# Two-layer network: chunked recurrent mixing, convolution branch, key-routed experts

A Trainium2 kernel in Tile, and a series of changes to it. Each change is traced through the code, then its result is given.

Each of the two layers normalises and modulates the activations, projects them with `float32r` matmuls split into `hi` and `lo` parts, mixes over time by a chunked recurrence beside a convolution branch, and ends in a routed expert stage. The work of the mixing stage is cut into generators that `job` registers and `step` advances, and the listed `needs` of a job are run to their end before its first step. `chain(g)` carries two head pairs through eight chunks: TensorE forms chunk products in PSUM tiles of tags `wp0` and `wp1`, VectorE masks them into `WT`, and `times_w`, `times_s` and the `sa` products update the state `S` and the output `oY`. Operands of each chunk are spilled to DRAM by `front` and loaded back on the sync queue by `load(c)`. PSUM and SBUF tiles share slots by tag, and the semaphores between engines follow from the tracked reads and writes of each tile.

## The inputs

The reference program's inputs, by name, type and shape:

~~~text
x: float32 [1, 256, 1024]
c: float32 [1, 1024]
ctx: float32 [1, 256, 1024]
c_ctx: float32 [1024]
ada_w: float32 [2, 1024, 6144]
ada_b: float32 [2, 6144]
norm1_g: float32 [2, 1024]
norm2_g: float32 [2, 1024]
w_in: float32 [2, 1024, 7584]
shift_mu: float32 [2, 2, 3488]
w0: float32 [2, 2, 1024]
w2: float32 [2, 2, 64, 1024]
a0: float32 [2, 2, 1024]
a2: float32 [2, 2, 64, 1024]
g2: float32 [2, 160, 1024]
k_k: float32 [2, 1024]
k_a: float32 [2, 1024]
r_k: float32 [2, 16, 64]
lnx_g: float32 [2, 1024]
lnx_b: float32 [2, 1024]
w_oA: float32 [2, 1024, 1024]
conv_w: float32 [2, 31, 1024]
cnorm_g: float32 [2, 1024]
cnorm_b: float32 [2, 1024]
w_oB: float32 [2, 1024, 1024]
gate_b: float32 [2, 2048]
w_out: float32 [2, 1024, 1024]
w_q: float32 [2, 1024, 2048]
sub_keys: float32 [2, 8, 2, 128, 128]
peer_u: float32 [2, 16384, 1024]
peer_v: float32 [2, 16384, 1024]
final_g: float32 [1024]
~~~

## The kernel

This version passes the check below. Parts that the changes do not touch are left out, as marked.

~~~python
from contextlib import ExitStack
import numpy as np
import concourse.bass as bass
import concourse.tile as tile
from concourse import mybir
from concourse._compat import with_exitstack
F32 = mybir.dt.float32
FR = mybir.dt.float32r
U32 = mybir.dt.uint32
I32 = mybir.dt.int32
AF = mybir.ActivationFunctionType
OP = mybir.AluOpType
AX = mybir.AxisListType
PSUM = bass.MemoryType.PSUM
DRAM = bass.MemoryType.DRAM
P = 128
D = 1024
KT = 8
SEQ = 256
HEAD = 64
CH = 64
NKEY = 128
NH = 8
TOPK = 16
NEG = -3.0e38
DECAY = float(np.exp(-0.5))
VEC = {}
# ... lines 28 to 34 left out
NVEC = _o
CST = {}
# ... lines 37 to 41 left out
NCST = _o
SEGS = [16, 8, 5, 4, 3, 2, 2, 2]
NCAND = sum(SEGS) + 8
def constants():
    c = np.zeros((P, NCST), np.float32)
    def put(name, a):
        o, n = CST[name]
        c[: a.shape[0], o:o + n] = a.reshape(a.shape[0], n)
# ... lines 50 to 60 left out
    put("iota", np.tile(np.arange(P, dtype=np.float32), (P, 1)))
    put("rst", np.tile((np.arange(256) % CH != 0).astype(np.float32), (P, 1)))
    return c
W_VEC, W_SMALL, W_LORA, W_RMS, W_TRI, W_MRG = 0.3, 0.15, 0.5, 0.5, 1.2, 0.11
FRONT, LEAD, DENSE = 0.94, 1.0, 8.0
LN0, LN1, OUT0, OUT1 = 7.8, 8.3, 8.4, 9.2
MU = 16
KY = 4
ADA_PE = 8
KRB, BKB = 3, 4
ADA_EARLY = 8
GATHER = (128, 0)
@with_exitstack
def body(ctx: ExitStack, tc: tile.TileContext, I, out):
# ... lines 75 to 77 left out
    const = ctx.enter_context(tc.tile_pool(name="const", bufs=1))
    wst = ctx.enter_context(tc.tile_pool(name="wst", bufs=2))
    dram = ctx.enter_context(tc.tile_pool(name="dram", bufs=1, space=DRAM))
    cst = const.tile([P, NCST], F32, name="cst")
    def C(name):
        o, n = CST[name]
        return cst[:, o:o + n]
    ident, bdones, maskw, maska, maskd, maskq, maskb, iota, rst = (C(n) for n in (
        "ident", "bdones", "maskw", "maska", "maskd", "maskq", "maskb", "iota", "rst"))
    heads = (slice(0, 64), slice(64, 128))
    ones = const.tile([P, P], F32, name="ones")
    dve.memset(ones, 1.0)
    eps = const.tile([P, 3], F32, name="eps")
# ... lines 91 to 94 left out
    def new_x(src, sl=slice(0, 512)):
        xp = xs.enter_context(tc.tile_pool(name="xp", bufs=1, side="right"))
        x = xp.tile([P, KT, 512], F32, name="X")
        for k in range(KT):
            sp.dma_start(x[:, k, sl], src[:, k, sl])
        return x, xp.tile([P, 512], F32, name="RS")
    xsrc = I["x"]
    def f32(a):
        return a.bitcast(F32)
    def split(src, hi, lo, eng=None):
        if eng is dve:
            dve.tensor_copy(hi, src)
        else:
            act.copy(hi, src)
        dve.tensor_sub(lo, src, f32(hi))
    HK = KT // 2
    def split_w(src, n=P, pool_w=wst):
        hi = pool_w.tile([P, KT, P], FR, tag="whi", name="whi")
        lo = pool_w.tile([P, KT, P], FR, tag="wlo", name="wlo")
        split(src, hi[:, :, :n], lo[:, :, :n])
        return hi, lo
    def load_w(src, pool_w=wst):
        raw = wst.tile([P, KT, P], F32, tag="wraw", name="wraw", bufs=2)
        sp.dma_start(raw, src)
        return split_w(raw, pool_w=pool_w)
    def dense(ps, w, x, start=True, stop=True, kt=KT):
        (wh, wl), (xh, xl) = w, x
        for k in range(kt):
            mm(ps, wh(k), xh(k), start=start and k == 0, stop=False)
            mm(ps, wh(k), xl(k), start=False, stop=False)
            mm(ps, wl(k), xh(k), start=False, stop=stop and k == kt - 1)
    def wk(w, n=P):
        hi, lo = w
        return (lambda k: hi[:, k, :n]), (lambda k: lo[:, k, :n])
    def xk(x, sl):
        hi, lo = x
        return (lambda k: hi[:, k, sl]), (lambda k: lo[:, k, sl])
    def seqs(ap):
        return ap.rearrange("p (s t) -> p s t", t=SEQ)
    def vec_of(t):
        def V(name, i=0, n=1):
            o, _ = VEC[name]
            return t[:, o + i:o + i + n]
        return V
    LAYER = []
    for l in range(2):
        vec0 = const.tile([P, 56], F32, tag="vec0", name="vec0", bufs=2)
        if l == 0:
            sp.dma_start(vec0, I["vec"][l, :, 0:56])
        mod = const.tile([P, 48, 2], F32, tag="mod", name="mod", bufs=2)
        AB = const.tile([P, 2, KT, 2], F32, tag="AB", name="AB", bufs=2)
        LAYER.append((vec0, vec_of(vec0), mod, AB))
    def ada_start(pool_s):
        sil = pool_s.tile([P, 2, D], F32, tag="sil", name="sil")
        sp.dma_start(sil, I["c"][None].to_broadcast([P, 2, D]))
        act.activation(sil, sil, AF.Silu)
        return sil
    def ada(l, nt, sil, pool_s, pool_w=wst, wtag="wraw", wbufs=2):
        _, V, mod, _ = LAYER[l]
        s0 = 0 if l == 0 or nt < 16 else 1
        raw = pool_w.tile([P, KT, P], F32, tag=wtag, name="adaraw", bufs=wbufs).rearrange("p k n -> p (k n)")
        sp.dma_start(raw, I["ada_w"][l, nt])
        for s in range(s0, 2):
            scr = pool_s.tile([P, D], F32, tag="ascr", name="ascr")
            dve.scalar_tensor_tensor(scr, raw, 1.0, sil[s] if isinstance(sil, list) else sil[:, s], op0=OP.mult, op1=OP.mult, accum_out=mod[:, nt, s:s + 1])
        dve.tensor_tensor(mod[:, nt, s0:2], mod[:, nt, s0:2], V("ada_b", nt).to_broadcast([P, 2 - s0]), op=OP.add)
    def mod_scale(l, i, ks=slice(0, KT)):
        _, V, mod, AB = LAYER[l]
        g, s = (("norm1_g", 1), ("norm2_g", 4))[i]
        if i:
            V = vec_of(vec)
        s0 = l * i
        n = ks.stop - ks.start
        dve.scalar_tensor_tensor(AB[:, i, ks, s0:], mod[:, s * 8 + ks.start:s * 8 + ks.stop, s0:], 1.0,
                                 V(g, ks.start, n).unsqueeze(2).to_broadcast([P, n, 2 - s0]), op0=OP.add, op1=OP.mult)
    def sum_sq(ps, sq, k, sl):
        act.activation(sq, X[:, k, sl], AF.Square)
        mm(ps, ones, sq, start=k == 0, stop=k == KT - 1)
        if k == KT - 1:
            rs = RS[:, :sl.stop - sl.start]
            act.activation(rs, ps, AF.Sqrt, bias=eps[:, 0:1], scale=1.0 / D)
            dve.reciprocal(rs, rs)
    for l in range(2):
# ... lines 178 to 182 left out
        EN = em.stop - em.start
        def norm_mod(tmp, sl, which, hi, lo, before=lambda k: None):
            n = sl.stop - sl.start
            for k in range(KT):
                before(k)
                t = tmp.tile([P, 512], F32, tag="nt", name="nt")
                dve.tensor_tensor(t[:, :n], X[:, k, sl], RS[:, :n], op=OP.mult)
                for s in range(sl.start // SEQ, sl.stop // SEQ):
                    o = s * SEQ - sl.start
                    act.activation(t[:, o:o + SEQ], t[:, o:o + SEQ], AF.Identity,
                                   bias=mod[:, which * 24 + k, s:s + 1], scale=AB[:, which, k, s:s + 1])
                split(t[:, :n], hi[:, k, :n], lo[:, k, :n])
        ogd = dram.tile([P, KT, 512], F32, tag="ogd", name="ogd")
        cvd = dram.tile([P, KT, 512], F32, tag="cvd", name="cvd")
        gtd = dram.tile([P, 16, 512], F32, tag="gtd", name="gtd")
        g1d = dram.tile([P, 2, 512], F32, tag="g1d", name="g1d")
        hstk = ctx.enter_context(ExitStack())
        hp = hstk.enter_context(tc.tile_pool(name="hp", bufs=1))
        hhi = hp.tile([P, KT, 512], FR, tag="hi", name="hhi")
        hlo = hp.tile([P, KT, 512], FR, tag="lo", name="hlo")
        with tc.tile_pool(name="ps1", bufs=2, space=PSUM) as ps1, tc.tile_pool(name="t1", bufs=2) as t1:
            if l == 0:
                sT = t1.tile([P, KT, 2], F32, name="sT")
# ... lines 206 to 208 left out
                def before(k):
                    for nt in (k, 8 + k):
# ... lines 211 to 213 left out
                        raw = t1.tile([P, KT, P], F32, tag="araw", name="adar", bufs=8)
                        sp.dma_start(raw, I["ada_w"][0, nt].rearrange("p (k n) -> p k n", k=KT))
                        ps = ps1.tile([P, 2], F32, tag="ap", name="ap")
# ... lines 217 to 221 left out
                X, RS = new_x(I["x"])
                sp.dma_start(cst, I["cst"])
                sp.dma_start(LAYER[1][0], I["vec"][1, :, 0:56])
                ssq = ps1.tile([P, 512], F32, tag="mm", name="ssq")
                for k in range(KT):
                    sq = t1.tile([P, 512], F32, tag="sq", name="sq")
# ... lines 228 to 231 left out
        vec = const.tile([P, NVEC], F32, tag="vec", name="vec")
        sp.dma_start(vec, I["vec"][l])
        V = vec_of(vec)
        c0 = const.tile([P, 28], F32, tag="c0", name="c0")
        dve.tensor_tensor(c0, V("mu0", 0, 28), V("mu1", 0, 28), op=OP.add)
        dve.tensor_scalar(c0, c0, -1.0, 1.0, op0=OP.mult, op1=OP.add)
        oka = const.tile([P, 8], F32, tag="oka", name="oka")
        dve.tensor_scalar(oka, V("k_a", 0, 8), -1.0, 1.0, op0=OP.mult, op1=OP.add)
        h = (hhi, hlo)
        if l:
            xsrc = dram.tile([P, KT, 512], F32, name="xd")
            sp.dma_start(xsrc[:, :, lat], X[:, :, lat])
        xs.close()
        with tc.tile_pool(name="psR", bufs=1, space=PSUM) as pr, tc.tile_pool(name="rw", bufs=1) as rw:
            Tn = rw.tile([P, 16, 16], F32, name="Tn")
# ... lines 247 to 249 left out
            for i in range(2):
                tt = rw.tile([P, 16, 64], F32, name=f"TT{i}")
                pool.memset(tt, 0.0)
                TTs.append(tt)
            def proj(nt, sl, tag="mm"):
                n = sl.stop - sl.start
                w = load_w(I["w_main"][l, nt])
                ps = pr.tile([P, 512], F32, tag=tag, name="pj", bufs=2)
                dense(ps[:, :n], wk(w), xk(h, sl))
                return ps
            def shift(ps, col, n, o, np_=P):
                act.activation(o[:np_, :n], ps[:np_, :n], AF.Copy, scale=c0[:np_, col:col + 1])
                os, pv = seqs(o[:np_, :n]), seqs(ps[:np_, :n])
                dve.scalar_tensor_tensor(os[:, :, 1:], pv[:, :, :SEQ - 1], V("mu0", col)[:np_], os[:, :, 1:],
                                         op0=OP.mult, op1=OP.add)
                dve.scalar_tensor_tensor(os[:, :, :SEQ - 1], pv[:, :, 1:], V("mu1", col)[:np_], os[:, :, :SEQ - 1],
                                         op0=OP.mult, op1=OP.add)
            VS = []
            for i in range(4):
                vt = rw.tile([P, 2, 2, P], F32, name=f"VS{i}")
                pool.memset(vt, 0.0)
                VS.append(vt)
            WT = []
            for i in range(2):
                wt = rw.tile([P, 2, 4, 2, 64], F32, name=f"WT{i}")
                pool.memset(wt, 0.0)
                WT.append(wt)
            def tmp(name, n=512):
                return rw.tile([P, 512], F32, tag="tmp", name=name, bufs=6)
            wa = {}
            for nt, nm in ((24, "w"), (25, "a")):
# ... lines 281 to 285 left out
                xs2 = [rw.tile([P, 512], FR, name=f"{nm}x{d}") for d in range(2)]
# ... lines 287 to 289 left out
            def dense_g(nt, sl, out):
                return dense_w(load_w(I["w_main"][l, nt]), sl, out)
            def dense_w(w, sl, out, m=P, x=h):
                n = sl.stop - sl.start
                (wh, wl), (xh, xl) = wk(w, m), xk(x, sl)
                ps = pr.tile([P, 512], F32, tag="dn", name="dn", bufs=2)
                for k in range(KT):
                    mm(ps[:m, :n], wh(k), xh(k), start=k == 0, stop=False)
                    mm(ps[:m, :n], wh(k), xl(k), start=False, stop=False)
                    mm(ps[:m, :n], wl(k), xh(k), start=False, stop=k == KT - 1)
                    if k % KY == KY - 1 and k < KT - 1:
                        yield
                out.append(ps)
            def conv(j):
                padc = rw.tile([P, 286], F32, tag="padc", name="padc")
                acc = rw.tile([P, 512], F32, tag="tx", name="acc")
                ux = rw.tile([P, SEQ], F32, tag="ux", name="ux")
                sg = rw.tile([P, 512], F32, tag="to", name="csg")
# ... lines 308 to 320 left out
            CV = {}
# ... lines 322 to 340 left out
            def gate(i):
                ps = []
                yield from dense_g(42 + i, em, ps)
                o = rw.tile([P, 512], F32, tag="gt", name="gt")
                act.activation(o[:, :EN], ps[0][:, :EN], AF.Sigmoid, bias=V("gate_b", i))
                act.dma_start(gtd[:, i, em], o[:, :EN])
                yield
            def lora_g(i):
                n = (128, 32)[i]
                raw = wst.tile([P, KT, P], F32, tag="wraw", name="wraw", bufs=2)
# ... lines 351 to 353 left out
                o = rw.tile([P, 512], F32, tag="gt", name="gz")
# ... lines 355 to 358 left out
            def conv_ln():
                cv = []
                for i in range(4):
                    c_ = rw.tile([P, 8, 2, CH], F32, tag=("KR", "BK")[i == 3], name="cln", bufs=(KRB, BKB)[i == 3]).rearrange("p a b t -> p (a b t)")
# ... lines 363 to 365 left out
                def total(parts, out):
                    a = rw.tile([P, 8, 2, CH], F32, tag="BK", name="cls", bufs=BKB).rearrange("p a b t -> p (a b t)")
# ... lines 368 to 376 left out
                    ps = pr.tile([P, 512], F32, tag="dn", name="lnp", bufs=2)
# ... lines 378 to 390 left out
                def square(i):
                    q = rw.tile([P, 8, 2, CH], F32, tag="BK", name="clq", bufs=BKB).rearrange("p a b t -> p (a b t)")
                    q = q.rearrange("p (k t) -> p k t", k=2)
                    act.activation(q[:, :, em], cv[i][:, :, em], AF.Square)
                    return q
# ... lines 396 to 406 left out
            def conv_split():
                cv = CV.pop("out")
                chi = hp.tile([P, KT, 512], FR, tag="hi", name="chi")
                clo = hp.tile([P, KT, 512], FR, tag="lo", name="clo")
                CV["hl"] = (chi, clo)
                for k in range(KT):
                    split(cv[k // 2][:, k % 2, em], chi[:, k, :EN], clo[:, k, :EN])
                    yield
            def yb(n):
                g = tmp("gy")
                sp.dma_start(g[:, :EN], gtd[:, 8 + n, em])
                ps = []
                yield from dense_w(load_w(I["w_oB"][l, n]), slice(0, EN), ps, x=CV["hl"])
                dve.tensor_tensor(g[:, :EN], g[:, :EN], ps[0][:, :EN], op=OP.mult)
                pool.dma_start(gtd[:, 8 + n, em], g[:, :EN])
                yield
            def g2_load():
                g = CV["g"] = []
                for i, (r0, n) in enumerate(((0, 128), (128, 32))):
                    raw = wst.tile([P, KT, P], F32, tag="wraw", name="g2r", bufs=2).rearrange("p k n -> p (k n)")
                    sp.dma_start(raw[:n], I["g2"][l, r0:r0 + n])
                    wh, wl = (rw.tile([P, D], FR, tag="BK", name="g2" + x, bufs=BKB) for x in "hl")
# ... lines 429 to 432 left out
                    gh, gl = (rw.tile([P, 512], FR, tag=x, name="g1" + x, bufs=2) for x in "kr")
# ... lines 434 to 436 left out
            def gg(j):
                if j == 0:
                    CV["o"] = [hp.tile([P, KT, 512], FR, tag=x, name="o" + x) for x in ("hi", "lo")]
                og = tmp("og")
                sp.dma_start(og[:, :EN], ogd[:, j, em])
                ps = pr.tile([P, 512], F32, tag="dn", name="gp", bufs=2)
# ... lines 443 to 451 left out
            def ada_early():
                class pl:
                    @staticmethod
                    def tile(shape, dt, tag, name):
                        return rw.tile(shape, dt, tag="KR", name=name, bufs=KRB)
                sil = []
                for s in range(2):
                    t = pl.tile([P, D], F32, "KR", "sil")
# ... lines 460 to 466 left out
            PRJ = {}
            def project(j):
                res = []
                for nm, nt, sl, nb in (("k", 8 + j, full, 2), ("r", j, em, 2), ("v", 16 + j, full, 2)):
                    x = rw.tile([P, 512], F32, tag=nm, name=nm, bufs=nb)
                    ps = []
                    yield from dense_g(nt, sl, ps)
                    shift(ps[0], nt, sl.stop - sl.start, x[:, sl])
                    res.append(x)
                    yield
                PRJ[j] = res
            def lora(j, up):
                js = slice(j * P, j * P + P)
                for nm in ("w", "a"):
                    wr = rw.tile([P, 2, P], F32, tag="lw", name="lw", bufs=1)
                    for hs in heads:
                        pool.dma_start(wr[hs], I[nm + "2"][l, :, :, js])
                    wh = rw.tile([P, 2, P], FR, tag="lwh", name="lwh", bufs=1)
                    wl = rw.tile([P, P], FR, tag="lwl", name="lwl", bufs=1)
# ... lines 486 to 488 left out
                    for d, hs in enumerate(heads):
                        x = wa[nm][d]
                        ps = pr.tile([P, 512], F32, tag="mm", name="up", bufs=2)
# ... lines 492 to 497 left out
            def head_rms(sq, n, epsv, name, tag, out):
                nb = n // P
                cp = pr.tile([P, 4, 2], F32, tag=tag, name=name + "c", bufs=2)
                for b in range(nb):
                    mm(cp[:, b], sq[:, b * P:b * P + P], bdones[:, 0:P:64], start=True, stop=True)
                rc = rw.tile([P, 4, 2], F32, tag="rc" + tag, name=name + "r", bufs=2)
# ... lines 504 to 510 left out
                bc = pr.tile([P, 512], F32, tag=tag, name=name + "b", bufs=2)
                for b in range(nb):
                    rb = rw.tile([P, 2, HEAD], F32, tag="rb" + tag, name=name + "x")
# ... lines 514 to 517 left out
            EE = {}
            SPL = []
            for g in range(4):
                SPL.append({n: dram.tile([8, P, 2, 2, w], F32, tag=f"{n}d{g}", name=n + "d") for n, w in
                            (("kr", 128), ("bk", 128), ("bt", 128), ("tt", 64))})
                SPL[g]["vt"] = dram.tile([4, P, 2, 2, P], F32, tag=f"vtd{g}", name="vtd")
            bond = dram.tile([8, P, 512], F32, tag="bond", name="bond")
            def spill(nm, j, d, src):
                pool.dma_start(SPL[j // 2][nm][:, :, j % 2, d].rearrange("c q n -> q c n"), src)
            def turn_over(nm, j, d, srcs):
                for i in range(0, len(srcs), 4):
                    n = min(4, len(srcs) - i)
                    tr = pr.tile([P, 4, P], F32, tag="mm", name="tr", bufs=2)
                    for m in range(n):
                        pe.transpose(tr[:, m], srcs[i + m], ident)
                    t = rw.tile([P, 4, P], F32, tag="bt", name="bt", bufs=2)
                    act.copy(t[:, :n], tr[:, :n])
                    pool.dma_start(SPL[j // 2][nm][i:i + n, :, j % 2, d].rearrange("c q n -> q c n"), t[:, :n])
                    yield W_SMALL
            def front(j):
# ... lines 538 to 547 left out
                if j % 2 == 0:
                    EE[j // 2] = rw.tile([P, 2, 2, 8], F32, tag="ee", name="ee", bufs=3)
                ee = EE[j // 2][:, j % 2]
                KR, BK, kds = [], [], []
                def cv(ap):
                    return ap.rearrange("p (s c) t -> p s c t", c=4)
                def c4(x):
                    return x.rearrange("p s (c t) -> p s c t", t=CH)
                def c22(x):
                    return x.rearrange("p s (m q t) -> p s m q t", q=2, t=CH)
                for d in range(2):
                    sg, a = up["w", d], up["a", d]
                    E = rw.tile([P, 8, CH + 1], F32, tag="E", name="E")
# ... lines 561 to 572 left out
                    kr = rw.tile([P, 8, 2, CH], F32, tag="KR", name="KR", bufs=KRB)
                    bk = rw.tile([P, 4, 4, CH], F32, tag="BK", name="BK", bufs=BKB)
                    def dv(ap, sl=full):
                        x = seqs(ap[:, sl])
                        return x if d == 0 else x[:, :, ::-1]
# ... lines 578 to 606 left out
                vr = rw.tile([P, 512], F32, tag="vr", name="vr", bufs=1)
# ... lines 608 to 610 left out
                TT = TTs[j % 2]
# ... lines 612 to 614 left out
            def bonus(j, kds, r, v):
# ... lines 616 to 620 left out
                bp = pr.tile([P, 512], F32, tag="mm", name="bp", bufs=2)
# ... lines 622 to 626 left out
            def solve(KR, BK, TT, extra):
                def sq(name, n=32, tag=None):
                    return rw.tile([P, 16, n], F32, tag="q" + (tag or name), name=name)
                def pt(name):
                    return pr.tile([P, 16, 32], F32, tag="mm", name=name, bufs=2)
# ... lines 632 to 665 left out
                for t in range(1, 16):
                    pv = prod[:, :t * t].rearrange("p (j i) -> p j i", j=t)
                    dve.tensor_tensor(pv, Xs[:, t, None, 0:t].to_broadcast([P, t, t]),
                                      Tn[:, 0:t, 0:t].rearrange("p i j -> p j i"), op=OP.mult)
                    dve.tensor_reduce(Tn[:, t, 0:t], pv, axis=AX.X, op=OP.add)
# ... lines 671 to 683 left out
                def merge(pq, lhs, rhs):
                    for u in range(16):
                        for q in quads:
                            mm(pq[q, u], lhs[q, u], rhs[q, u], start=True, stop=True)
                        if u % MU == MU - 1:
                            yield W_MRG * MU
                PA = sq("PA", tag="Dq")
# ... lines 691 to 704 left out
                for u in range(16):
                    for hh in range(2):
                        mm(pq[hi_[hh], u], Of[lo_[hh], u], T32[lo_[hh], u], start=True, stop=True)
                    if u % MU == MU - 1:
                        yield W_MRG * MU / 2
                for x in hi_:
                    act.copy(PB[x], pq[x])
                yield W_SMALL
                for x in lo_:
                    act.copy(TT[x, :, 0:32], Td[x])
                yield W_SMALL
                pq = pt("m5")
                for u in range(16):
                    for hh in range(2):
                        mm(pq[lo_[hh], u], PB[hi_[hh], u], Td[hi_[hh], u], start=True, stop=True)
                    if u % MU == MU - 1:
                        yield W_MRG * MU / 2
                for x in lo_:
                    act.copy(TT[x, :, 32:64], pq[x])
                yield W_SMALL
                for x in hi_:
                    act.copy(TT[x, :, 32:64], Td[x])
                yield W_SMALL
                next(ex)
                yield W_SMALL
            OY = {}
            def chain(g):
                pairs = range(2)
                ee = EE.pop(g)
                oY = rw.tile([P, 2, 512], F32, tag="oY", name="oY", bufs=1)
                for p in pairs:
                    OY[2 * g + p] = oY[:, p]
                mw3 = maskw.rearrange("p (i t) -> p i t", t=64)
                em_at = lambda c: both or c >= 4
                pd = [(p, d) for p in pairs for d in range(2)]
                KR, BK, BT, TT = {}, {}, {}, {}
                def load(c):
                    sl = SPL[g]
                    kr = KR[c] = rw.tile([P, 2, 2, 2, 64], F32, tag="ckr", name="ckr", bufs=3)
                    if em_at(c):
                        sp.dma_start(kr.rearrange("q p d i t -> q p d (i t)"), sl["kr"][c])
                    else:
                        sp.dma_start(kr[:, :, :, 0], sl["kr"][c, :, :, :, 0:64])
                    BK[c] = rw.tile([P, 2, 2, P], F32, tag="cbk", name="cbk", bufs=2)
                    sp.dma_start(BK[c], sl["bk"][c])
                    x = heads[c % 2]
                    sp.dma_start(VS[c % 4][x], sl["vt"][c // 2, x])
                    TT[c] = rw.tile([P, 2, 2, 64], F32, tag="ctt", name="ctt", bufs=2)
                    sp.dma_start(TT[c], sl["tt"][c])
                    if c < 7:
                        BT[c] = rw.tile([P, 2, 2, P], F32, tag="BV", name="BV", bufs=2)
                        sp.dma_start(BT[c], sl["bt"][c])
                def wprod(c, h):
                    hs, half = heads[h], heads[c % 2]
                    wp = pr.tile([P, 2, 2, 2, 64], F32, tag=f"wp{h}", name="wp")
                    for p, d in pd:
                        bk = BK[c][hs, p, d]
                        if em_at(c):
                            mm(wp[:, p, d], bk, KR[c][hs, p, d], start=True, stop=True)
                        else:
                            mm(wp[half, p, d, 0], bk[:, c % 2 * 64:c % 2 * 64 + 64], KR[c][hs, p, d, 0],
                               start=True, stop=True)
                    return wp.rearrange("q p d i t -> q (p d) i t")
                def wmask(c, h, wp):
                    W = WT[c % 2]
                    m = mw3[:, 0:2] if c % 2 == 0 else mw3[:, 2:0:-1]
                    if em_at(c):
                        dve.tensor_tensor(W[:, h], wp, m[:, None].to_broadcast([P, 4, 2, 64]), op=OP.mult)
                    else:
                        x = heads[c % 2]
                        dve.tensor_tensor(W[x, h, :, 0], wp[x, :, 0], m[x, None, 0].to_broadcast([64, 4, 64]), op=OP.mult)
                def times_w(o, c, i, alone):
                    for n, (p, d) in enumerate(pd):
                        for h, hs in enumerate(heads):
                            l_, r_ = WT[c % 2][:, h, p * 2 + d, i], VS[c % 4][:, p, d, hs]
                            if i:
                                l_, r_ = r_, l_
                            mm(o[hs, p, d], l_, r_, start=n == 0, stop=alone and n == 3)
                def times_s(o, c, i, S):
                    for n, (p, d) in enumerate(pd):
                        for hs in heads:
                            l_, r_ = KR[c][hs, p, d, i], S[hs, p, d]
                            if i:
                                l_, r_ = r_, l_
                            mm(o[hs, p, d], l_, r_, start=False, stop=n == 3)
                load(0)
                for h in range(2):
                    wmask(0, h, wprod(0, h))
                load(1)
                yield
                S = {0: None}
                for c in range(9):
                    yc = c - 1 if c and em_at(c - 1) else None
                    last = c >= 7
                    if c < 8:
                        bs = pr.tile([P, 2, 2, 2, 64], F32, tag="p1", name="p1")
                        times_w(bs[:, 0], c, 0, S[c] is None)
                    sy = pr.tile([P, 2, 2, 2, 64], F32, tag="p2", name="p2")
                    if yc is not None:
                        y = sy[:, 1]
                        times_w(y, yc, 1, S[yc] is None)
                    if c < 8 and S[c] is not None:
                        times_s(bs[:, 0], c, 0, S[c])
                    if yc is not None and S[yc] is not None:
                        times_s(y, yc, 1, S[yc])
                    if c < 8:
                        B = rw.tile([P, 2, 2, 64], F32, tag="B", name="B", bufs=2)
                        act.copy(B, bs[:, 0])
                    if not last:
                        wp = wprod(c + 1, 0)
                    if yc is not None:
                        s0, t0 = yc // 4 * SEQ, yc % 4 * CH
                        for d, ov in ((0, oY[:, :, s0 + t0:s0 + t0 + CH]),
                                      (1, oY[:, :, s0 + SEQ - CH - t0:s0 + SEQ - t0][:, :, ::-1])):
                            if yc % 4 < 2:
                                dve.tensor_copy(ov, y[:, :, d])
                            else:
                                dve.tensor_tensor(ov, ov, y[:, :, d], op=OP.add)
                    if not last:
                        wmask(c + 1, 0, wp)
# ... lines 825 to 829 left out
                    sa = sy[:, 0]
                    for p, d in pd:
                        for hs in heads:
                            mm(sa[hs, p, d], TT[c][hs, p, d], B[hs, p, d], start=True, stop=True)
                    if not last:
                        wp = wprod(c + 1, 1)
                    for h, hs in enumerate(heads):
                        (dve.tensor_copy if h else act.copy)(VS[c % 4][heads[1 - c % 2], :, :, hs], sa[hs])
                    if not last:
                        wmask(c + 1, 1, wp)
                    yield
                    if not last:
                        for p, d in pd:
                            for hs in heads:
                                mm(bs[hs, 1, p, d], BT[c][:, p, d, hs], VS[c % 4][:, p, d, hs], start=True, stop=True)
                        Sn = rw.tile([P, 2, 2, 64], F32, tag="S", name="S", bufs=3)
                        if S[c] is not None:
                            dve.tensor_tensor(Sn, bs[:, 1], S[c], op=OP.add)
                        dve.tensor_tensor(Sn, bs[:, 1] if S[c] is None else Sn,
                                          ee[:, :, :, c].unsqueeze(3).to_broadcast([P, 2, 2, 64]), op=OP.mult)
                        S[c + 1] = Sn
                        yield
            def tail(j):
# ... lines 853 to 855 left out
                mp_ = pr.tile([P, 512], F32, tag="mm", name="mu", bufs=2)
                mm(mp_[:, :EN], bdones, o[:, em], start=True, stop=True)
                xc = rw.tile([P, 512], F32, tag="tx", name="xc")
                dve.scalar_tensor_tensor(xc[:, em], mp_[:, :EN], -1.0 / HEAD, o[:, em], op0=OP.mult, op1=OP.add)
                sq = rw.tile([P, 512], F32, tag="to", name="osq")
# ... lines 861 to 872 left out
            def job(gen, t0, t1, n, *needs):
                jobs.append([t0, t1, n, gen, needs, 0])
                return len(jobs) - 1
            def step(i):
                t0, t1, n, gen, needs, k = jobs[i]
                for d in needs if k == 0 else ():
                    while jobs[d][3] is not None:
                        step(d)
                w = next(gen, jobs)
                if w is jobs:
                    jobs[i][3] = None
                else:
                    jobs[i][5] = k + (w or 1)
            def due(i):
                t0, t1, n, gen, needs, k = jobs[i]
                return t0 + (t1 - t0) * min(1.0, k / n)
            NF = 4 * W_LORA + 2 * W_RMS + 15 * W_TRI + 15 * W_VEC + 12 * W_SMALL + 32 * W_MRG * 2 + 3.2
            pj, fj, cj = {}, {}, {}
            pj[0] = job(project(0), -LEAD - 0.3, -LEAD, 24)
            fj[0] = job(front(0), -LEAD, 0, NF, pj[0])
            pj[1] = job(project(1), -LEAD, -LEAD * 0.4, 24, pj[0])
            cv0 = job(conv(0), -LEAD * 0.4, 0, 16)
            job(conv_sum(0), 0, 0.5, 19, cv0)
            order = []
# ... lines 897 to 901 left out
            for a, j in order:
# ... lines 903 to 909 left out
                else:
                    g, n = lora_g(j), 1
                t1 = t + n * DENSE / njobs
                prev = job(g, t, t1, 8 * n, *([] if prev is None else [prev]))
                if a == "p":
# ... lines 915 to 918 left out
            for j in range(1, 8):
                fj[j] = job(front(j), FRONT * (j - 1), FRONT * j, NF, pj[j], fj[j - 1])
            for g in range(4):
                cj[g] = job(chain(g), 2 * g + 1, 2 * g + 3, 25, fj[2 * g], fj[2 * g + 1], *([cj[g - 1]] if g else []))
# ... lines 923 to 938 left out
        with tc.tile_pool(name="psO", bufs=1, space=PSUM) as po, tc.tile_pool(name="op", bufs=1) as op_:
            def t(name, bufs=2):
                return op_.tile([P, EN], F32, tag=name, name=name, bufs=bufs)
            loc = slice(0, EN)
            def ada_next(n):
                for _ in range(min(n * (1 - l), len(aq))):
                    ada(0, aq.pop(0), sil, op_, op_, "araw", 3)
# ... lines 946 to 948 left out
            mhi = op_.tile([P, KT, EN], FR, name="mhi")
            mlo = op_.tile([P, KT, EN], FR, name="mlo")
            for n in range(8):
# ... lines 952 to 955 left out
                ps = po.tile([P, 512], F32, tag="mm2", name="ya", bufs=2)
# ... lines 957 to 961 left out
            X, RS = new_x(xsrc, em)
            ssq = po.tile([P, 512], F32, tag="ssq", name="ssq")
            for n in range(8):
                w = load_w(I["w_out"][l, n])
                ps = po.tile([P, 512], F32, tag="mm", name="ops", bufs=2)
# ... lines 967 to 975 left out
        NG = GATHER[l]
        ND = EN - NG
        NTT, NDT = EN // P, ND // P
        cat = EN == SEQ
        TB = 32
        NTB = ND // TB
        GB = 4
        gd = dram.tile([NTB, P, P * TB], F32, name=f"gd{l}")
        with tc.tile_pool(name="psS", bufs=1, space=PSUM) as pps, tc.tile_pool(name="pw", bufs=1) as pw:
            hl = pw.tile([P, KT, 2, EN], FR, name="hl")
            class _TP:
                @staticmethod
                def tile(shape, dt, tag, name):
                    return pw.tile([P, EN], dt, tag="ge", name=name, bufs=4 if both else 6)
# ... lines 990 to 993 left out
            NS = len(early)
            Sd = dram.tile([NS, P, ND], F32, name=f"Sd{l}")
            G_of, S_of, W_of, A_of, V_of = {}, {}, {}, {}, {}
            turn = [0]
            def load_3(src):
                turn[0] += 1
                return load_w(src, pw if l and turn[0] % 3 == 0 else wst)
# ... lines 1001 to 1014 left out
            def halves(out, ps):
                t = pw.tile([P, EN], F32, tag="hv", name="hv", bufs=2)
                act.copy(t, ps[:, EN:2 * EN])
                dve.tensor_tensor(out, ps[:, :EN], t, op=OP.add)
            def usplit(e):
                W_of[e] = load_3(I["u"][l, e])
            def ge_tile(name):
                return pw.tile([P, EN], F32, tag="ge", name=name, bufs=4 if both else 6)[:, :ND]
            def ustage(e):
                ps = pps.tile([P, 512], F32, tag="s", name="sE", bufs=2)
# ... lines 1025 to 1037 left out
            def fill(n):
                budget[0] += n
                while nu[0] < NS and budget[0] >= 1:
                    if nu[0] == 0:
                        usplit(early[0])
                    nu[0] += 1
                    if nu[0] < NS:
                        usplit(early[nu[0]])
                    ustage(early[nu[0] - 1])
                    budget[0] -= 1
            if NG:
                eiG = pw.tile([P, NH * TOPK], I32, name="eiG")
                wG = pw.tile([P, NH, TOPK], F32, name="wG")
                sG = pw.tile([P, 2, NH * TOPK], F32, name="sG")
                hT = pw.tile([P, D], F32, name="hT")
                accG = pw.tile([P, D], F32, name="accG")
                pool.memset(accG, 0.0)
            GQ = []
            ng = [0]
            def fetch():
                k = ng[0]
                if not NG or k == NH * TOPK:
                    return
                g = pw.tile([P, 2 * D], F32, tag="gu", name="gu", bufs=3)
                pool.indirect_dma_start(g, None, I[f"uv{l}"], bass.IndirectOffsetOnAxis(ap=eiG[:, k:k + 1].bitcast(U32), axis=0),
                                        bounds_check=NKEY * NKEY - 1, oob_is_err=True)
                GQ.append((k, g))
                ng[0] += 1
            def expert():
# ... lines 1067 to 1069 left out
                scr = pw.tile([P, D], F32, tag="ascr", name="gscr")
# ... lines 1071 to 1078 left out
            pp = Rt.enter_context(tc.tile_pool(name="psP", bufs=1, space=PSUM))
            pq = Rt.enter_context(tc.tile_pool(name="pq", bufs=1))
            Vt = pq.tile([P, NTT, 2, NH, TOPK], F32, name="Vt")
            It = pq.tile([P, NTT, 2, NH, TOPK], U32, name="It")
            unit = NS / (16 * (3.0 if l else 6.0) + NTT * 40 + ND * 0.3)
            def query(j):
                w = load_3(I["w_q"][l, j])
                ps = pp.tile([P, 512], F32, tag="m", name="qps", bufs=2)
                times_h(ps, w, EN)
                qT = pq.tile([P, EN], F32, tag="qT", name="qT", bufs=2)
# ... lines 1089 to 1092 left out
                ky = pq.tile([P, P], F32, tag="ky", name="ky", bufs=2)
# ... lines 1094 to 1096 left out
            for j in range(16):
# ... lines 1098 to 1101 left out
                sps = pp.tile([P, NTT, P], F32, tag="m", name="sps", bufs=2)
                for tt in range(NTT):
                    mm(sps[:, tt], qT[:, tt * P:tt * P + P], ky, start=True, stop=True)
                s = pq.tile([P, 4, P], F32, tag="s", name="s", bufs=2)
                act.copy(s[:, :NTT], sps)
                for tt in range(NTT):
                    scr = pq.tile([P, P], F32, tag="scr", name="scr", bufs=2)
# ... lines 1109 to 1117 left out
            rT = pq.tile([P, 3, ND], F32, name="rT").rearrange("p a b -> p (a b)")
            i1T, i2T, wT = (rT[:, i * ND:(i + 1) * ND] for i in range(3))
            def route(tt):
                own = tt >= NDT
                If = pq.tile([P, 2, NH, TOPK], F32, tag="If", name="If")
                dve.tensor_copy(If, It[:, tt])
                dve.tensor_scalar(If[:, 0], If[:, 0], float(NKEY), None, op0=OP.mult)
                cand = pq.tile([P, 2, NH, NCAND], F32, tag="cand", name="cand")
# ... lines 1126 to 1133 left out
                best = pq.tile([P, NH, TOPK], F32, tag="best", name="best")
                pos = pq.tile([P, NH, TOPK], U32, tag="pos", name="pos")
                for hh in range(NH):
                    cx = cand[:, 0, hh]
                    scr = pq.tile([P, P], F32, tag="scr", name="scr", bufs=2)
# ... lines 1139 to 1145 left out
                pf = pq.tile([P, NH, TOPK], F32, tag="pf", name="pf")
                dve.tensor_copy(pf, pos)
                ef = pq.tile([P, NH, TOPK], F32, tag="ef", name="ef")
                for hh in range(NH):
                    for k in range(TOPK):
                        scr = pq.tile([P, P], F32, tag="scr", name="scr", bufs=2)
# ... lines 1152 to 1154 left out
                ei = pq.tile([P, 3, NH * TOPK], I32, tag="ei", name="ei")
                dve.tensor_copy(eiG if own else ei[:, 0], ef.rearrange("p h k -> p (h k)"))
                wt = wG if own else pq.tile([P, NH, TOPK], F32, tag="wt", name="wt")
                dve.tensor_tensor(wt, best, best[:, :, 0:1].to_broadcast([P, NH, TOPK]), op=OP.subtract)
                act.activation(wt, wt, AF.Exp)
                sm = pq.tile([P, NH], F32, tag="sm", name="sm")
# ... lines 1161 to 1163 left out
                if own:
                    for hf in range(2):
                        ps = pp.tile([P, 512], F32, tag="m", name="hTp", bufs=2)
# ... lines 1167 to 1176 left out
                e2 = pq.tile([P, 2, NH * TOPK], F32, tag="If", name="e2")
                dve.tensor_copy(e2, ei[:, 1:3])
                tps = pp.tile([P, 3, P], F32, tag="m", name="tps", bufs=2)
# ... lines 1180 to 1184 left out
            def gates(tb):
                Gs = pq.tile([P, P, TB], F32, tag="Gs", name="Gs", bufs=2)
                def build(t4):
                    t0 = tb * TB + t4 * 4
                    B = pq.tile([P, 4, P], F32, tag="ob", name="ob", bufs=2)
# ... lines 1190 to 1196 left out
                    A_ = pq.tile([P, 4, P], F32, tag="s", name="oa", bufs=2)
# ... lines 1198 to 1203 left out
                for t4 in range(TB // 4):
                    A_, B = nb
                    if t4 + 1 < TB // 4:
                        nb = build(t4 + 1)
                    gp = pp.tile([P, 4, P], F32, tag="m", name="gp", bufs=2)
# ... lines 1209 to 1224 left out
            ppa = ctx_a.enter_context(tc.tile_pool(name="psA", bufs=1, space=PSUM))
            pm = ctx_a.enter_context(tc.tile_pool(name="pm", bufs=1))
            acc = [[ppa.tile([P, 512], F32, tag=f"v{t}{d}", name="v") for d in range(2)] for t in range(NDT)]
            def gload(b):
                g = pm.tile([P, NTB, GB, TB], F32, tag="G", name="Gt", bufs=(4, 3)[l])
                sp.dma_start(g, gd[:, :, b * GB * TB:(b + 1) * GB * TB].rearrange("n p c -> p n c"))
                G_of[b] = g
            def astage(e):
# ... lines 1233 to 1241 left out
                ah = pm.tile([P, ND], FR, tag="ah", name="ah", bufs=2)
                al = pm.tile([P, ND], FR, tag="al", name="al", bufs=2)
                split(ge, ah, al)
                A_of[e] = (ah, al)
            def vsplit(e):
                raw = pm.tile([P, D], F32, tag="vraw", name="vraw", bufs=(2, 4)[l])
                sp.dma_start(raw, I["v"][l, e])
                vh = pm.tile([P, D], FR, tag="vh", name="vh", bufs=(2, 3)[l])
                vl = pm.tile([P, D], FR, tag="vl", name="vl", bufs=(2, 3)[l])
                split(raw, vh, vl)
                V_of[e] = (vh, vl)
            def vstage(e, first, last):
                (ah, al), (vh, vl) = A_of.pop(e), V_of.pop(e)
                for t in range(NDT):
                    ts = slice(t * P, t * P + P)
                    for i, (a, v) in enumerate(((ah, vh), (al, vh), (ah, vl))):
                        for d in range(2):
                            mm(acc[t][d], a[:, ts], v[:, d * 512:d * 512 + 512], start=first and i == 0,
                               stop=last and i == 2)
# ... lines 1261 to 1301 left out
            for t in range(NDT):
                y = pm.tile([P, D], F32, tag=("vraw", "vh", "vl")[t % 3], name="y", bufs=(2, (4, 3, 3)[t % 3])[l])
# ... lines 1304 to 1308 left out
            ssq = pps.tile([P, 512], F32, tag="s", name="ssq", bufs=2)
            for n in range(8):
                tp = ppa.tile([P, 512], F32, tag=f"v{n % NDT}{n // NDT % 2}", name="yT")
# ... lines 1312 to 1317 left out
                sq = pw.tile([P, EN], F32, tag="ge", name="sq", bufs=4 if both else 6)
# ... lines 1319 to 1322 left out
    with tc.tile_pool(name="tf", bufs=2) as tf:
        for k in range(KT):
            t = tf.tile([P, SEQ], F32, tag="fo", name="fo")
            dve.scalar_tensor_tensor(t, X[:, k, lat], V("final_g", k), RS[:, :SEQ], op0=OP.mult, op1=OP.mult)
            sp.dma_start(out[:, k], t)
def layouts(x, c, ctx, c_ctx, ada_w, ada_b, norm1_g, norm2_g, w_in, shift_mu, w0, w2, a0, a2, g2,
            k_k, k_a, r_k, lnx_g, lnx_b, w_oA, conv_w, cnorm_g, cnorm_b, w_oB, gate_b, w_out,
            w_q, sub_keys, peer_u, peer_v, final_g):
    A = np.ascontiguousarray
    L = ada_w.shape[0]
    def cols(v):
        return v.reshape(-1, P).T
    def tiles(w):
        n = w.shape[2] // P
        return A(w.reshape(L, KT, P, n, P).transpose(0, 3, 2, 1, 4))
# ... lines 1338 to 1343 left out
        def put(name, a):
            of, n = VEC[name]
            vec[l, : a.shape[0], of:of + n] = a
# ... lines 1347 to 1376 left out
def kernel(**inputs):
# ... lines 1378 to 1382 left out
    aps = {k: nc.dram_tensor(f"in_{k}", v.shape, mybir.dt.from_np(v.dtype), kind="ExternalInput").ap()
           for k, v in arrays.items()}
    out = nc.dram_tensor("out_0", (P, KT, SEQ), F32, kind="ExternalOutput").ap()
# ... lines 1386 to 1391 left out
~~~

## The check

Each version is built for the chip and then run in the instruction-level simulator with its race detector on. The run must end, and the outputs must be finite and agree with the reference within bounds. A version can fail by a data race (a PSUM bank conflict among them), a semaphore race, a deadlock, NaN or inf, wrong values, a read of memory that it has not written, or a refusal by the build. The simulator fills memory that was never written with NaN and refuses most reads of bytes that still belong to an earlier tile. Tile gives a tile its slot at its first write; tiles of one tag take their slots in the order in which the code first writes them, while other ready work may be reordered; a deadlock over slots is found when the kernel is built.

## Change 1, to the kernel above

This one passes the check and is taken as given; a later change starts from it.

~~~diff
--- before.py
+++ after.py
@@ -62,8 +62,8 @@
     put("rst", np.tile((np.arange(256) % CH != 0).astype(np.float32), (P, 1)))
     return c
 W_VEC, W_SMALL, W_LORA, W_RMS, W_TRI, W_MRG = 0.3, 0.15, 0.5, 0.5, 1.2, 0.11
-FRONT, LEAD, DENSE = 0.94, 1.0, 8.0
-LN0, LN1, OUT0, OUT1 = 7.8, 8.3, 8.4, 9.2
+FRONT, LEAD, DENSE = 0.94, 1.0, 7.5
+LN0, LN1, OUT0, OUT1 = 7.0, 7.5, 7.6, 8.3
 MU = 16
 KY = 4
 ADA_PE = 8
~~~

## Change 2, on top of change 1

~~~diff
--- before.py
+++ after.py
@@ -754,29 +754,30 @@
                     if c < 7:
                         BT[c] = rw.tile([P, 2, 2, P], F32, tag="BV", name="BV", bufs=2)
                         sp.dma_start(BT[c], sl["bt"][c])
-                def wprod(c, h):
-                    hs, half = heads[h], heads[c % 2]
-                    wp = pr.tile([P, 2, 2, 2, 64], F32, tag=f"wp{h}", name="wp")
-                    for p, d in pd:
-                        bk = BK[c][hs, p, d]
-                        if em_at(c):
-                            mm(wp[:, p, d], bk, KR[c][hs, p, d], start=True, stop=True)
-                        else:
-                            mm(wp[half, p, d, 0], bk[:, c % 2 * 64:c % 2 * 64 + 64], KR[c][hs, p, d, 0],
-                               start=True, stop=True)
-                    return wp.rearrange("q p d i t -> q (p d) i t")
-                def wmask(c, h, wp):
+                def wprod(c, p):
+                    half = heads[c % 2]
+                    wp = pr.tile([P, 4, 2, 64], F32, tag="wp", name="wp")
+                    for h, hs in enumerate(heads):
+                        for d in range(2):
+                            bk = BK[c][hs, p, d]
+                            if em_at(c):
+                                mm(wp[:, h * 2 + d], bk, KR[c][hs, p, d], start=True, stop=True)
+                            else:
+                                mm(wp[half, h * 2 + d, 0], bk[:, c % 2 * 64:c % 2 * 64 + 64], KR[c][hs, p, d, 0],
+                                   start=True, stop=True)
+                    return wp
+                def wmask(c, p, wp):
                     W = WT[c % 2]
                     m = mw3[:, 0:2] if c % 2 == 0 else mw3[:, 2:0:-1]
                     if em_at(c):
-                        dve.tensor_tensor(W[:, h], wp, m[:, None].to_broadcast([P, 4, 2, 64]), op=OP.mult)
+                        dve.tensor_tensor(W[:, p], wp, m[:, None].to_broadcast([P, 4, 2, 64]), op=OP.mult)
                     else:
                         x = heads[c % 2]
-                        dve.tensor_tensor(W[x, h, :, 0], wp[x, :, 0], m[x, None, 0].to_broadcast([64, 4, 64]), op=OP.mult)
+                        dve.tensor_tensor(W[x, p, :, 0], wp[x, :, 0], m[x, None, 0].to_broadcast([64, 4, 64]), op=OP.mult)
                 def times_w(o, c, i, alone):
                     for n, (p, d) in enumerate(pd):
                         for h, hs in enumerate(heads):
-                            l_, r_ = WT[c % 2][:, h, p * 2 + d, i], VS[c % 4][:, p, d, hs]
+                            l_, r_ = WT[c % 2][:, p, h * 2 + d, i], VS[c % 4][:, p, d, hs]
                             if i:
                                 l_, r_ = r_, l_
                             mm(o[hs, p, d], l_, r_, start=n == 0, stop=alone and n == 3)
@@ -788,8 +789,8 @@
                                 l_, r_ = r_, l_
                             mm(o[hs, p, d], l_, r_, start=False, stop=n == 3)
                 load(0)
-                for h in range(2):
-                    wmask(0, h, wprod(0, h))
+                for p in pairs:
+                    wmask(0, p, wprod(0, p))
                 load(1)
                 yield
                 S = {0: None}
@@ -799,9 +800,8 @@
                     if c < 8:
                         bs = pr.tile([P, 2, 2, 2, 64], F32, tag="p1", name="p1")
                         times_w(bs[:, 0], c, 0, S[c] is None)
-                    sy = pr.tile([P, 2, 2, 2, 64], F32, tag="p2", name="p2")
                     if yc is not None:
-                        y = sy[:, 1]
+                        y = pr.tile([P, 2, 2, 64], F32, tag="p3", name="p3")
                         times_w(y, yc, 1, S[yc] is None)
                     if c < 8 and S[c] is not None:
                         times_s(bs[:, 0], c, 0, S[c])
@@ -811,23 +811,21 @@
                         B = rw.tile([P, 2, 2, 64], F32, tag="B", name="B", bufs=2)
                         act.copy(B, bs[:, 0])
                     if not last:
-                        wp = wprod(c + 1, 0)
+                        wmask(c + 1, 0, wprod(c + 1, 0))
                     if yc is not None:
                         s0, t0 = yc // 4 * SEQ, yc % 4 * CH
                         for d, ov in ((0, oY[:, :, s0 + t0:s0 + t0 + CH]),
                                       (1, oY[:, :, s0 + SEQ - CH - t0:s0 + SEQ - t0][:, :, ::-1])):
                             if yc % 4 < 2:
-                                dve.tensor_copy(ov, y[:, :, d])
+                                act.copy(ov, y[:, :, d])
                             else:
                                 dve.tensor_tensor(ov, ov, y[:, :, d], op=OP.add)
-                    if not last:
-                        wmask(c + 1, 0, wp)
                     if c < 6:
                         load(c + 2)
                     yield
                     if c == 8:
                         break
-                    sa = sy[:, 0]
+                    sa = pr.tile([P, 2, 2, 64], F32, tag="p2", name="p2")
                     for p, d in pd:
                         for hs in heads:
                             mm(sa[hs, p, d], TT[c][hs, p, d], B[hs, p, d], start=True, stop=True)
~~~

The change computes and masks the chunk products per pair through one `wp` tag, reorders `WT` to match, and gives `y` its own `p3` tile. Two things are to be checked: whether each product that `wmask` stores in `WT` sits where `times_w` reads it, and whether every tile of `wp`, `p2` and `p3` has its last reader written before that tag's next tile is first written.

`wprod` puts head `h`, direction `d` of a pair at `wp[:, h * 2 + d]`, and `wmask` stores that tile in `W[:, p]`. `times_w` reads `WT[c % 2][:, p, h * 2 + d, i]`, the same index, so this place holds. Each of these tags has one slot, since `pr` has `bufs=1`. In a trip, pair 0 is masked before `wprod(c + 1, 1)`, `sa` is copied into `VS`, and `y` is read into `oY`, all before the tag's next tile is written. That place holds too.

Inside one `wp` tile, 4·2·64 fp32 make 2 KiB per partition, one bank. Head 0 takes its operands from partitions 0-63 and head 1 from 64-127, which are different row tiles. In either branch both heads write the same partitions of `wp`.

The matmul for `h` 0, `d` 1 is followed directly by `h` 1, `d` 0. Their columns are disjoint and no semaphore stands between them. The Trainium skill's PSUM page states that different row tiles cannot access one bank at once and that software must synchronise them. These two collide.

Verdict: it fails with a data race.

Result: the version failed with a data race.

~~~text
PsumBankConflict: PSUM bank conflict (core 0): PE WRITE(wp_2372) and the earlier PE WRITE(wp_2372) both use PSUM bank 4, partitions 0-31, and nothing orders them: the earlier instruction is PE instruction #1057 and engine PE is only synchronized with PE instructions through #933. PSUM collision: two Tensor Engine matmuls from different row tiles (stationary operands at SBUF partitions 0 and 64, tiling mode 64x128) write the same PSUM bank quadrant (partitions 0-127 and 0-127) without ordering. The PE array runs different row tiles of one tiling mode concurrently; on trn2 this is NRT error 1004 (PSUM_COLLISION) at 4 or more fp32 columns per matmul and silently wrong sums at 1-2 columns. Order the two with a semaphore wait, or put them on different banks. (neuron-cc's scheduler fences such pairs, in a pass concourse does not run; Tile serializes the accesses to each PSUM bank.)
[cut]
~~~

## Change 3, to the kernel above

~~~diff
--- before.py
+++ after.py
@@ -754,18 +754,19 @@
                     if c < 7:
                         BT[c] = rw.tile([P, 2, 2, P], F32, tag="BV", name="BV", bufs=2)
                         sp.dma_start(BT[c], sl["bt"][c])
-                def wprod(c, h):
-                    hs, half = heads[h], heads[c % 2]
-                    wp = pr.tile([P, 2, 2, 2, 64], F32, tag=f"wp{h}", name="wp")
-                    for p, d in pd:
-                        bk = BK[c][hs, p, d]
-                        if em_at(c):
-                            mm(wp[:, p, d], bk, KR[c][hs, p, d], start=True, stop=True)
-                        else:
-                            mm(wp[half, p, d, 0], bk[:, c % 2 * 64:c % 2 * 64 + 64], KR[c][hs, p, d, 0],
-                               start=True, stop=True)
-                    return wp.rearrange("q p d i t -> q (p d) i t")
-                def wmask(c, h, wp):
+                def wprod(c, p):
+                    half = heads[c % 2]
+                    wp = pr.tile([P, 4, 2, 64], F32, tag="wp", name="wp")
+                    for h, hs in enumerate(heads):
+                        for d in range(2):
+                            bk = BK[c][hs, p, d]
+                            if em_at(c):
+                                mm(wp[:, h * 2 + d], bk, KR[c][hs, p, d], start=True, stop=True)
+                            else:
+                                mm(wp[half, h * 2 + d, 0], bk[:, c % 2 * 64:c % 2 * 64 + 64], KR[c][hs, p, d, 0],
+                                   start=True, stop=True)
+                    return wp
+                def wmask(c, p, wp):
                     W = WT[c % 2]
                     m = mw3[:, 0:2] if c % 2 == 0 else mw3[:, 2:0:-1]
                     if em_at(c):
~~~

The change makes `wprod` compute one pair's products for both heads under a single `wp` tag and renames the second parameter of `wmask` to `p`. Two things are to be checked: whether the `h` in the body of `wmask` selects the intended slice of `WT` at every call, and whether the product stored at each `WT` index is the one `times_w` reads there.

`wmask` has lost its parameter `h`, so `W[:, h]` reads the `h` of `chain`. In `for h in range(2):` it equals the argument. In the trips, `wmask(c + 1, 0, wp)` finds `h` at 1, left by that loop or by `for h, hs in enumerate(heads):`, so pair 0 lands in `W[:, 1]`. For chunk 0, `wprod` and `wmask` put pair 0, head 1 at index 2 + `d` of slice 0, where `times_w`, reading `[:, h, p * 2 + d, i]`, takes it for head 0, pair 1. Both places spoil values, which the final comparison would show.

An earlier fault lies in the first `wprod(0, 0)`. `wp` holds 4·2·64 fp32, 2 KiB per partition, one bank. Head 0's operands start at partition 0 and head 1's at 64, and both heads write the same partitions of `wp`.

The product for `h` 0, `d` 1 is followed by `h` 1, `d` 0 with no semaphore wait between. By the Trainium skill's PSUM page, different row tiles must not access one bank at the same time. The two writes race before any mask reads `wp`.

Verdict: it fails with a data race.

Result: the version failed with a data race.

~~~text
PsumBankConflict: PSUM bank conflict (core 0): PE WRITE(wp_2318) and the earlier PE WRITE(wp_2318) both use PSUM bank 4, partitions 0-31, and nothing orders them: the earlier instruction is PE instruction #1038 and engine PE is only synchronized with PE instructions through #933. PSUM collision: two Tensor Engine matmuls from different row tiles (stationary operands at SBUF partitions 0 and 64, tiling mode 64x128) write the same PSUM bank quadrant (partitions 0-127 and 0-127) without ordering. The PE array runs different row tiles of one tiling mode concurrently; on trn2 this is NRT error 1004 (PSUM_COLLISION) at 4 or more fp32 columns per matmul and silently wrong sums at 1-2 columns. Order the two with a semaphore wait, or put them on different banks. (neuron-cc's scheduler fences such pairs, in a pass concourse does not run; Tile serializes the accesses to each PSUM bank.)
[cut]
~~~

## Change 4, to the kernel above

~~~diff
--- before.py
+++ after.py
@@ -827,7 +827,7 @@
                     yield
                     if c == 8:
                         break
-                    sa = sy[:, 0]
+                    sa = pr.tile([P, 2, 2, 64], F32, tag="p2", name="p2")
                     for p, d in pd:
                         for hs in heads:
                             mm(sa[hs, p, d], TT[c][hs, p, d], B[hs, p, d], start=True, stop=True)
~~~

The change gives `sa` a new PSUM tile of tag `p2` instead of the first half of `sy`, which keeps the same tag. Two things are to be checked: whether the last read of `y` in `sy` is written before the first write of `sa` needs the slot, and whether a `sy` that is never written, as when `yc` is None, leaves the slot free.

Tag `p2` has one slot, as `pr` has `bufs=1`. In a trip with `yc` set, `times_w(y, yc, 1, S[yc] is None)` and, where a state exists, `times_s` write `sy[:, 1]`. The `dve` instructions into `ov` read `y`, and they stand before the first `mm(sa[hs, p, d], ...)`. They need nothing from `sa`, so they finish, free the slot, and `sa` takes it. The eight matmuls over `pd` and `heads` write all of `sa`. Both copies into `VS` read it in the same trip, before the next `times_w` on a `y`.

A tile takes its slot at its first write. With `yc` None, as at `c` 0, no line writes `sy`, so it holds no slot and `sa` enters a free one. At `c` 8, `y` is written and read and no `sa` follows.

For `g` above 0, the job of `chain(g)` lists `cj[g - 1]` among its needs, and `step` runs that to its end first, so two chains never compete for `p2`. Each tile's readers precede the next tile's first write, and the values are unchanged.

Verdict: it passes the check.

Result: the version passed the check.
